# A change to a kernel

A Trainium2 kernel in raw Bass. Each change is traced through the code before it is run; then its result is given, and at the end why.

## The inputs

From the reference program:

~~~python
D_MODEL = 2048
BATCH = 1
SEQ = 256
DEPTH = 1
CHUNK = 64
EPS = 1e-6
GMLP_BLOCK = 128
GMLP_WIDTH = D_MODEL // 2
GMLP_GROUPS = 8
GMLP_GROUP_DIM = GMLP_WIDTH // GMLP_GROUPS
HEAD_DIM = 64
N_Q_HEADS = 16
N_KV_HEADS = 4
GQA_GROUP = N_Q_HEADS // N_KV_HEADS
WINDOW = 128
WINDOW_CHUNKS = WINDOW // CHUNK
Q_WIDTH = N_Q_HEADS * HEAD_DIM
KV_WIDTH = N_KV_HEADS * HEAD_DIM
N_BUCKETS = 32
MAX_DISTANCE = 128
D_FF = 4 * D_MODEL
CONV_WIDTH = 3
OFF_U = 0
OFF_V = OFF_U + GMLP_WIDTH
OFF_Q = OFF_V + GMLP_WIDTH
OFF_K = OFF_Q + Q_WIDTH
OFF_KV = OFF_K + KV_WIDTH
OFF_GA = OFF_KV + KV_WIDTH
OFF_GB = OFF_GA + D_MODEL
IN_COLS = OFF_GB + D_MODEL
kernel_name = "hybrid_gmlp_swa_sink_block"
_drawn_inputs = setup_inputs
def setup_inputs(seed: int = 0) -> dict:
    key = jax.random.key(seed)
    ks = jax.random.split(key, 20)
    f32 = jnp.float32
    nrm = lambda k, shp, sc: jax.random.normal(k, shp, f32) * sc
    return {
        "x": nrm(ks[0], (BATCH, SEQ, D_MODEL), 1.0),
        "ln_pre_mix": 1.0 + nrm(ks[1], (D_MODEL,), 0.05),
        "w_in": nrm(ks[2], (D_MODEL, IN_COLS), D_MODEL ** -0.5),
        "ln_v_g": 1.0 + nrm(ks[3], (GMLP_WIDTH,), 0.05),
        "ln_v_b": nrm(ks[4], (GMLP_WIDTH,), 0.02),
        "w_spatial": nrm(ks[5], (GMLP_GROUPS, GMLP_BLOCK, GMLP_BLOCK), GMLP_BLOCK ** -0.5),
        "b_spatial": 1.0 + nrm(ks[6], (GMLP_GROUPS, GMLP_BLOCK), 0.1),
        "rel_bias": nrm(ks[7], (N_BUCKETS, N_Q_HEADS), 0.2),
        "sinks": nrm(ks[8], (N_Q_HEADS,), 0.5),
        "w_a_out": nrm(ks[9], (GMLP_WIDTH, D_MODEL), GMLP_WIDTH ** -0.5),
        "w_b_out": nrm(ks[10], (Q_WIDTH, D_MODEL), Q_WIDTH ** -0.5),
        "w_o": nrm(ks[11], (D_MODEL, D_MODEL), D_MODEL ** -0.5),
        "ln_post_mix": 1.0 + nrm(ks[12], (D_MODEL,), 0.05),
        "ln_pre_ffn": 1.0 + nrm(ks[13], (D_MODEL,), 0.05),
        "w_up": nrm(ks[14], (D_MODEL, 2 * D_FF), D_MODEL ** -0.5),
        "conv_w": nrm(ks[15], (CONV_WIDTH, 2 * D_FF), CONV_WIDTH ** -0.5),
        "w_down": nrm(ks[16], (D_FF, D_MODEL), D_FF ** -0.5),
        "ln_post_ffn": 1.0 + nrm(ks[17], (D_MODEL,), 0.05),
    }
def setup_inputs(seed=0):
    import zlib
    import numpy as np
    out = dict(_drawn_inputs(seed))
    spreads = {}
    factors = {'ln_v_b': 5.617, 'sinks': 8.0}
    for name, (base, spread) in spreads.items():
        noise = np.random.default_rng([zlib.crc32(name.encode()), seed]).standard_normal(out[name].shape)
        drawn = base * np.exp(spread * noise) if base else spread * noise
        out[name] = __import__('jax').numpy.asarray(drawn.astype(out[name].dtype))
    for name, factor in factors.items():
        out[name] = (out[name] * factor).astype(out[name].dtype)
    return out
~~~

## The kernel

This version passes the check below. Parts that the changes do not touch are left out, as marked.

~~~python
import math
from contextlib import ExitStack
import concourse.bass as bass
from concourse import mybir
ALU = mybir.AluOpType
ACT = mybir.ActivationFunctionType
AX = mybir.AxisListType
F32 = mybir.dt.float32
F32R = mybir.dt.float32r
P = 128
S = 256
T = S // P
D = 2048
KD = D // P
# ... lines 15 to 30 left out
UNIT = 2048
HALF = UNIT // 2
RAW = 4
RING = 4
GC = 256
SW = 1024
STORED = FF // GC - 2
# ... lines 38 to 45 left out
N_WO = N_Y + 2 * 2 * D // GC
# ... lines 47 to 56 left out
def block_program(nc, x, x_t, pre_gains, w_in, ln_v_g, ln_v_b, w_spatial, b_spatial, rel_bias, sinks, w_a_out, w_b_out,
# ... lines 58 to 65 left out
    with ExitStack() as ctx:
        def sb(name, shape, dt=F32):
            return ctx.enter_context(nc.sbuf_tensor(name, shape, dt))
        def sem(name):
            return ctx.enter_context(nc.semaphore(name))
        raw = sb("raw", [P, RAW, UNIT])
        w_hi = sb("w_hi", [P, RING, HALF], F32R)
        w_lo_padded = sb("w_lo", [P, RING, HALF + P], F32R)
        w_lo = w_lo_padded[:, :, 0:HALF]
        w_lo_shifted = [w_lo_padded[:, slot, 2:2 + HALF] for slot in range(RING)]
        actT = sb("actT", [P, KD, 2, S], F32R)
# ... lines 77 to 140 left out
        forms = actT[:].rearrange("p k a s -> p (k a s)")
        B1, B2, BT, BLK = 0, 512, 1536, 512
        b_hi, b_lo = forms[:, 0:7 * BLK], forms[:, 7 * BLK:14 * BLK]
        s_hi, s_lo = forms[:, 7168:7680], forms[:, 7680:8192]
        a_hi, a_lo = a_parts[:, 0, :], a_parts[:, 1, :]
        pair_hi, pair_lo = b_hi[:, 0:2 * BLK], b_lo[:, 0:2 * BLK]
        b22_parts = ((b_hi[:, 2 * BLK:BT], b_lo[:, 2 * BLK:BT]), (forms[:, 14 * BLK:15 * BLK], forms[:, 15 * BLK:16 * BLK]))
# ... lines 148 to 157 left out
        def two(v):
            return v.rearrange("p (b c) -> p b c", b=2)
        def quarters(block):
            return block.rearrange("p (a b c) -> p a b c", a=2, b=2)
# ... lines 162 to 168 left out
        raw_landed = [sem(f"raw_landed{i}") for i in range(RAW)]
# ... lines 170 to 182 left out
        hi_ready = sem("hi_ready")
        lo_ready = sem("lo_ready")
        half_used = sem("half_used")
        copied = sem("copied")
        summed = sem("summed")
# ... lines 188 to 238 left out
        form_summed = sem("form_summed")
        form_hi = sem("form_hi")
        form_lo = sem("form_lo")
# ... lines 242 to 254 left out
        x_lo_landed = [sem(f"x_lo_landed{i}") for i in range(RING // 2)]
# ... lines 256 to 259 left out
        LAST_SQ, LAST_SUM = (22, 23), (24, 25)
# ... lines 261 to 267 left out
        SUMS, HALVES_HI = 7, 5
        class Sweep:
            def __init__(self, index, start, units, sevens, src, sums, s123, s4, p_bank, behind=None, block_sums=None):
                self.index, self.start, self.units, self.sevens = index, start, units, sevens
                self.src, self.sums, self.s123, self.s4, self.p_bank = src, sums, s123, s4, p_bank
                self.stored = FIRST[0] if index == 1 else 0
                self.block_sums = sums if block_sums is None else block_sums
                self.place = behind.place + 2 * (behind.units - len(behind.sevens)) if behind else 0
                self.ring_start = behind.ring_start if behind else start
                self.middle = range(sevens[0], sevens[-1] + 1)
                self.left = range(sevens[-1] + 1, units)
                self.done = (behind.done if behind else []) + [start + 2 * u + j + 1 for u in range(units)
                                                               if u not in sevens for j in range(2)]
                self.sevens_done = start + 2 * sevens[-1] + 2
        WO_SEVENS = (3, 5)
        wo_sweep = Sweep(0, N_WO, KD // 2, WO_SEVENS, gates, wo_sums, wo_s123, wo_s4, 0)
        down0 = Sweep(1, N_DOWN, FF // P // 2, DOWN_SEVENS[0], ffT, yn[0], None, None, 0)
        down1 = Sweep(2, N_DOWN + FF // P, FF // P // 2, DOWN_SEVENS[1], ffT, yn[1], None, None, 4, behind=down0, block_sums=sums1)
        FORMS = (0, len(WO_SEVENS), len(WO_SEVENS) + len(DOWN_SEVENS[0]))
        class Unit:
            def __init__(self, sweep, u):
                self.sweep = sweep
                self.k = 2 * u
                self.before = sweep.start + 2 * u
                self.slot = u % RAW
                self.landed = 16 * (self.before // 2 // RAW + 1)
                sevens = [x for x in sweep.sevens if x < u]
                self.forms = FORMS[sweep.index] + len(sevens)
                self.place = sweep.place + 2 * (u - len(sevens))
                self.freed = sweep.start + 2 * (sevens[-1] + 1 if sevens else 0)
                self.seven = u in sweep.sevens
                self.first = u == sweep.sevens[0]
                self.last = u == sweep.sevens[-1]
                self.early_sums = self.first or self.seven and u - 2 not in sweep.sevens
            def free_at(self, j):
                place = self.place + j
                return self.sweep.done[place - RING] if place >= RING else self.sweep.ring_start + place - RING + 1
        WO_SUMS, WO_HALVES, DOWN_SUMS, DOWN_HI, DOWN_LO = SUMS * FORMS[1], HALVES_HI * FORMS[1], 3, 4, 3
        class DownUnit(Unit):
# ... lines 307 to 312 stand in the diff
                used = [w.start + 2 * v + 2 for w in (down0, down1) for v in w.sevens]
                self.part_free = used[n - 2] if n > 1 else N_DOWN
                self.last_seven_done = used[n - 1] if n else N_DOWN
                self.pair = self.place % RING // 2
                before = [Unit(w, v) for w in (down0, down1)[:sweep.index] for v in range(w.stored, STORED)
                          if v not in w.sevens and (w is not sweep or v < u)]
                self.x_lo_at = 16 * (1 + sum(v.place % RING // 2 == self.pair for v in before))
        CONV = 6
        YS = 3
        def head_at(i):
            return i // REP * REP + i % 2 * 2 + i % REP // 2
        def att_base(kv, n):
            return kv * sum(ATT) + n * ATT[0]
        block = ctx.enter_context(nc.Block())
        @block.sync
        def _(sp):
            def load(m, slot, src):
                if not (isinstance(m, int) and m == 0):
                    sp.wait_ge(lo_ready, 8 * m + (2 * slot - 6))
                dst = raw[:, slot, :].rearrange("p (k c) -> p k c", k=src.shape[1])
                sp.dma_start(dst, src).then_inc(raw_landed[slot], 16)
            def load_x(i):
                k0, k1 = XPIECES[i]
# ... lines 336 to 343 left out
            for c in range(2):
                sp.dma_start(raw[:, 0, c * 512:(c + 1) * 512], w_in[:, 0, OFF_V + c * 512:OFF_V + (c + 1) * 512])\
                  .then_inc(first_half_landed[c], 16)
            load_x(1)
            for c, landed in enumerate((second_half_landed, raw_landed[0])):
                sp.dma_start(raw[:, 0, HALF + c * 512:HALF + (c + 1) * 512],
                             w_in[:, 1, OFF_V + c * 512:OFF_V + (c + 1) * 512]).then_inc(landed, 16)
            for k, landed in ((2, third_half_landed), (3, raw_landed[1])):
                load_x(k)
                sp.dma_start(raw[:, 1, k % 2 * HALF:(k % 2 + 1) * HALF], w_in[:, k, OFF_V:OFF_V + SW]).then_inc(landed, 16)
# ... lines 354 to 380 left out
            for s in range(RAW):
                sp.wait_ge(lo_ready, N_UP + 2 * s - 6)
                both = w_up[:, 4 * s:4 * s + 4, :].rearrange("p k (g c) -> p g k c", g=2)[:, :, :, 0:GC]
                sp.dma_start(raw[:, s, :].rearrange("p (g k c) -> p g k c", g=2, k=4), both).then_inc(raw_landed[s], 16)
# ... lines 385 to 395 left out
            def load_token_forms(unit):
                parts = token_forms[unit.k // 2, :, :]
                if unit.seven:
                    if unit.part_landed > 16:
                        sp.wait_ge(half_used, unit.part_free)
                    sp.dma_start(s_parts[:, unit.part, :].bitcast(F32), parts[:, P:12 * P]).then_inc(s_parts_landed[unit.part], 16)
# ... lines 402 to 405 left out
            for sweep in (down0, down1):
                for u in range(sweep.units):
                    unit = DownUnit(sweep, u)
                    sp.wait_ge(lo_ready, unit.before - 6)
                    sp.dma_start(raw[:, unit.slot, :].rearrange("p (k c) -> p k c", k=2),
                                 w_down[:, unit.k:unit.k + 2, (sweep.index - 1) * SW:sweep.index * SW])\
                      .then_inc(raw_landed[unit.slot], 16)
# ... lines 413 to 418 left out
            sp.wait_ge(lo_ready, down1.sevens_done)
# ... lines 420 to 442 left out
        def _(act):
            def split(m, h, fresh=False, free=None):
                if fresh and h == 2:
                    act.wait_ge(third_half_landed, 16)
                else:
                    act.wait_ge(raw_landed[h // 2], 16 * m + 16)
                if not fresh:
                    act.wait_ge(half_used, 8 * m + (h - RING + 1 if free is None else free))
                act.activation(w_hi[:, h % RING, :], raw[:, h // 2, h % 2 * HALF:(h % 2 + 1) * HALF], ACT.Copy)\
                   .then_inc(hi_ready, 1)
            def split_xs(m, h, src, free=None):
                act.wait_ge(half_used, 8 * m + (h - RING + 1 if free is None else free))
                act.activation(xs[:, 0, h % RING, :], src, ACT.Copy)
                split(m, h, free=free)
            def copy_out(g, bank, used):
                act.wait_ge(half_used, used)
                if not (isinstance(g, int) and g == 0):
                    act.wait_ge(summed, g)
# ... lines 461 to 466 left out
            def split_rows(which, before, quarter):
                for k in range(4 * quarter, 4 * quarter + 4):
                    act.wait_ge(tr_done, before + k + 1)
                    act.activation(actT[:, k, 0, :], ps[:, 4 + k % 4, 0:S], ACT.Copy, scale=gvec[:, which, k:k + 1])\
                       .then_inc(hi_split, 1)
            def split_early(m, h):
                act.wait_ge(raw_landed[h // 2], 16 * m + 16)
                act.activation(early_hi[h], raw[:, h // 2, h % 2 * HALF:(h % 2 + 1) * HALF], ACT.Copy).then_inc(hi_ready, 1)
            def split_first_rows(which, before, t):
                tokens = slice(t * P, (t + 1) * P)
                for k in range(4):
                    act.wait_ge(tr_done, before + 4 * t + k + 1)
# ... lines 479 to 482 left out
            def root(col, t, before):
                act.wait_ge(ms_done, before + t + 1)
# ... lines 485 to 491 left out
            for c, ready in enumerate((first_columns_ready, hi_ready)):
                act.wait_ge(first_half_landed[c], 16)
                act.activation(w_hi[:, 0, c * 512:(c + 1) * 512], raw[:, 0, c * 512:(c + 1) * 512], ACT.Copy).then_inc(ready, 1)
            for c, (landed, ready) in enumerate(((second_half_landed, first_columns_ready), (raw_landed[0], hi_ready))):
                act.wait_ge(landed, 16)
# ... lines 497 to 620 left out
            def y_turn(i, first=False):
                m = i + N_Y // 8
                g = 4 * i + G_Y
                for h in range(8):
# ... lines 625 to 642 left out
                    if h == (4 if first else 3):
                        if first:
                            act.wait_ge(scaled, G_Y)
                        for off in (0, KD):
                            part = gates[:, bass.ds(4 * i + off, 4), :]
                            act.activation(part, part, ACT.Sigmoid).then_inc(sig_done, 1)
# ... lines 649 to 652 left out
            y_turn(0, first=True)
            with act.Fori(1, (N_WO - N_Y) // 8) as i:
                y_turn(i)
            def round_given(unit):
                block = raw[:, unit.slot, :]
                act.wait_ge(raw_landed[unit.slot], unit.landed)
                act.wait_ge(half_used, unit.freed)
                act.activation(b_hi[:, B2:BT], block[:, 2 * BLK:4 * BLK], ACT.Copy).then_inc(form_hi, 1)
                act.activation(b_hi[:, B1:B2], block[:, 0:BLK], ACT.Copy).then_inc(form_hi, 1)
                act.activation(a_hi, given(unit), ACT.Copy).then_inc(form_hi, 1)
            def round_sums(unit):
                n = SUMS * unit.forms
                sums = unit.sweep.sums
                act.wait_ge(form_summed, n + 2)
                act.activation(b_hi[:, BT:BT + 2 * BLK], sums[:, 0, :], ACT.Copy).then_inc(form_hi, 1)
                act.wait_ge(form_summed, n + 6)
                act.activation(s_hi[:, 0:3 * P], unit.sweep.s123, ACT.Copy)
                act.activation(s_hi[:, 3 * P:4 * P], unit.sweep.s4, ACT.Copy).then_inc(form_hi, 1)
                act.wait_ge(form_summed, n + 7)
                act.activation(b_hi[:, BT + 2 * BLK:BT + 4 * BLK], sums[:, 1, :], ACT.Copy).then_inc(hi_ready, 2)
            def b_half(unit, j):
                slot = (unit.place + j) % RING
                act.wait_ge(half_used, unit.free_at(j))
# ... lines 676 to 687 stand in the diff
            def round_block_sums(unit):
                sums = unit.sweep.block_sums
                act.wait_ge(form_summed, unit.summed + 1)
                if unit.turn:
                    act.wait_ge(middle_products_done, unit.turn)
                act.activation(b_hi[:, BT:BT + 2 * BLK], sums[:, 0, :], ACT.Copy).then_inc(form_hi, 1)
                act.wait_ge(form_summed, unit.summed + 3)
                act.wait_ge(half_used, unit.last_seven_done)
                act.activation(b_hi[:, BT + 2 * BLK:BT + 4 * BLK], sums[:, 1, :], ACT.Copy).then_inc(hi_ready, 2)
            def middle(sweep, behind_first=None):
                for u in sweep.middle:
                    unit = Unit(sweep, u) if sweep is wo_sweep else DownUnit(sweep, u)
                    if unit.seven and sweep is wo_sweep:
# ... lines 701 to 712 stand in the diff
                act.activation(sweep.sums[:, 1, 0:BLK], ps[:, sweep.p_bank, :], ACT.Copy).then_inc(u_copied, 1)
            act.wait_ge(br_lo, 4)
            for t in range(T):
                act.dma_start(x2[:, t, :], x[t * P:(t + 1) * P, :]).then_inc(x2_landed[t], 16)
            act.dma_start(gain, ln_post_mix.partition_broadcast(P)).then_inc(small["gain"], 16)
            for h in range(2 * WO_SEVENS[0]):
                b_half(Unit(wo_sweep, h // 2), h % 2)
                if h == 1:
                    copy_out(G_UP - 2, 0, N_WO - 2)
                if h == 3:
                    copy_out(G_UP - 1, 2, N_WO)
            act.wait_ge(y_step, YS * D // GC)
            middle(wo_sweep)
            for h in range(wo_sweep.left[0] * 2, KD):
                if h == KD - 1:
                    copy_p1(wo_sweep)
                b_half(Unit(wo_sweep, h // 2), h % 2)
            for i in range(2):
                m = N_WO // 8 + 2 + i
                for h in range(8):
                    split_xs(m, h, gates[:, 8 * i + h, :])
                    if i == 0 and h == 3:
                        for t in range(T):
# ... lines 736 to 780 left out
            def up_turn(it, forms=True, first_forms=False):
                m = it + N_UP // 8
                for h in range(8):
                    split(m, h)
                    if forms and h == 2:
# ... lines 786 to 791 left out
            up_turn(1, forms=False)
# ... lines 793 to 838 left out
        def _(dve):
            def split(m, h, shifted=True):
                dve.wait_ge(hi_ready, 8 * m + (h + 1))
                lo = w_lo_shifted[h % RING] if shifted else w_lo[:, h % RING, :]
                dve.tensor_tensor(lo, raw[:, h // 2, h % 2 * HALF:(h % 2 + 1) * HALF],
                                  w_hi[:, h % RING, :].bitcast(F32), ALU.subtract).then_inc(lo_ready, 1)
            def split_xs(m, h, src):
                dve.wait_ge(hi_ready, 8 * m + (h + 1))
                dve.tensor_tensor(xs[:, 1, h % RING, :], src, xs[:, 0, h % RING, :].bitcast(F32), ALU.subtract)
                split(m, h, shifted=False)
            def add_out(g, bank, dst):
                dve.wait_ge(copied, g + 1)
                dve.tensor_tensor(dst, ps[:, bank:bank + 2, 0:S], lo_part, ALU.add).then_inc(summed, 1)
            def add_scaled(g, bank, dst):
                add_out(g, bank, dst)
                dve.wait_ge(summed, g + 1)
# ... lines 855 to 859 left out
            def recip(col, t, before):
                dve.wait_ge(rt_done, before + t + 1)
                dve.reciprocal(stat[:, RECIP + col + t:RECIP + col + t + 1], stat[:, ROOT + col + t:ROOT + col + t + 1])\
                   .then_inc(rs_done, 1)
                dve.wait_ge(rs_done, before + t + 1)
            def split_x(k):
# ... lines 866 to 869 left out
                dve.scalar_tensor_tensor(out=actT[:, k, 1, :], in0=xT[:, k, :], scalar=gvec[:, 0, k:k + 1],
                                         in1=actT[:, k, 0, :].bitcast(F32), op0=ALU.mult,
                                         op1=ALU.subtract).then_inc(lo_split, 1)
            def split_rows(which, before, quarter):
                for k in range(4 * quarter, 4 * quarter + 4):
                    dve.wait_ge(hi_split, before + k + 1)
                    dve.scalar_tensor_tensor(out=actT[:, k, 1, :], in0=ps[:, 4 + k % 4, 0:S],
                                             scalar=gvec[:, which, k:k + 1], in1=actT[:, k, 0, :].bitcast(F32),
                                             op0=ALU.mult, op1=ALU.subtract).then_inc(lo_split, 1)
            def split_early(m, h):
                dve.wait_ge(hi_ready, 8 * m + (h + 1))
                dve.tensor_tensor(early_lo[h], raw[:, h // 2, h % 2 * HALF:(h % 2 + 1) * HALF],
                                  early_hi[h].bitcast(F32), ALU.subtract).then_inc(lo_ready, 1)
            def split_first_rows(which, before, t):
                tokens = slice(t * P, (t + 1) * P)
                for k in range(4):
                    dve.wait_ge(hi_split, before + 4 * t + k + 1)
                    dve.scalar_tensor_tensor(out=actT[:, k, 1, tokens], in0=ps[:, 4 + k, tokens],
                                             scalar=gvec[:, which, k:k + 1], in1=actT[:, k, 0, tokens].bitcast(F32),
                                             op0=ALU.mult, op1=ALU.subtract).then_inc(lo_split, 1)
# ... lines 890 to 992 left out
            def gate_turn(kv, n, first=False):
# ... lines 994 to 1028 left out
                dve.tensor_tensor(sc, sc, spread(TOP), ALU.subtract).then_inc(att, 1)
                dve.tensor_tensor(soft[:, SHIFT, :], sink[:, heads], soft[:, TOP, :], ALU.subtract).then_inc(att, 1)
# ... lines 1031 to 1057 left out
            def branch(g, bank, c, which, is_out=False):
                done = YS * c
                if which == 0:
                    if not is_out:
                        add_out(g, bank, ysum)
                    dve.wait_ge(summed, g + 1)
                    dve.tensor_tensor(yprod, ysum, gates[:, bass.ds(2 * c, 2), :], ALU.mult).then_inc(y_step, 1)
                else:
                    dve.wait_ge(y_step, done + 1)
                    add_out(g, bank, ysum)
                    dve.wait_ge(summed, g + 1)
# ... lines 1069 to 1071 left out
            def y_turn(i, first=False):
                m = i + N_Y // 8
                g = 4 * i + G_Y
                for h in range(8):
                    if first and h in (1, 3):
                        for q in (h - 1, h):
                            dve.wait_ge(br_hi, q + 1)
                            src = uT[:, 4 * q:4 * q + 4, :] if q < 2 else qT[:, 4 * q - G8:4 * q - G8 + 4, :]
                            dve.tensor_tensor(actT[:, 4 * q:4 * q + 4, 1, :], src,
                                              actT[:, 4 * q:4 * q + 4, 0, :].bitcast(F32), ALU.subtract)\
# ... lines 1082 to 1103 left out
            def sweep_out(bank, t, dst, gains, ready, count):
                dve.wait_ge(ready, count)
                dve.tensor_tensor(two(dst), ps[:, bank + 2 * t:bank + 2 * t + 2, :], two(gains), ALU.mult)\
                   .then_inc(sw_out, 1)
            def sum_forms(unit, done):
                n = SUMS * unit.forms
                sweep = unit.sweep
                block = raw[:, unit.slot, :]
                t13, t2, t4 = two(sweep.sums[:, 0, :]), sweep.sums[:, 1, 0:BLK], sweep.sums[:, 1, BLK:2 * BLK]
                b21, b22 = block[:, 2 * BLK:3 * BLK], block[:, 3 * BLK:4 * BLK]
# ... lines 1114 to 1116 left out
                dve.wait_ge(lo_ready, done)
                dve.wait_ge(raw_landed[unit.slot], unit.landed)
                dve.tensor_tensor(s1, a21, a22, ALU.add).then_inc(form_summed, 1)
                dve.tensor_tensor(t13, quarters(block)[:, :, 1, :], quarters(block)[:, 0, :, :], ALU.subtract).then_inc(form_summed, 1)
                dve.wait_ge(form_summed, n + 1)
                dve.tensor_tensor(s2, s1, a11, ALU.subtract).then_inc(form_summed, 1)
                dve.tensor_tensor(s3, a11, a21, ALU.subtract).then_inc(form_summed, 1)
                dve.wait_ge(form_summed, n + 2)
                dve.tensor_tensor(t2, b22, sweep.sums[:, 0, 0:BLK], ALU.subtract).then_inc(form_summed, 1)
                dve.wait_ge(form_summed, n + 3)
                dve.tensor_tensor(sweep.s4, a12, s2, ALU.subtract).then_inc(form_summed, 1)
                dve.wait_ge(form_summed, n + 5)
                dve.tensor_tensor(t4, b21, t2, ALU.subtract).then_inc(form_summed, 1)
            def sum_blocks(unit, done):
                sums = unit.sweep.block_sums
                block = raw[:, unit.slot, :]
                t2, t4 = sums[:, 1, 0:BLK], sums[:, 1, BLK:2 * BLK]
                b21, b22 = block[:, 2 * BLK:3 * BLK], block[:, 3 * BLK:4 * BLK]
                dve.wait_ge(lo_ready, done)
                dve.wait_ge(raw_landed[unit.slot], unit.landed)
                dve.tensor_tensor(two(sums[:, 0, :]), quarters(block)[:, :, 1, :], quarters(block)[:, 0, :, :], ALU.subtract)\
                   .then_inc(form_summed, 1)
                dve.wait_ge(form_summed, unit.summed + 1)
                dve.tensor_tensor(t2, b22, sums[:, 0, 0:BLK], ALU.subtract).then_inc(form_summed, 1)
                dve.wait_ge(form_summed, unit.summed + 2)
                dve.tensor_tensor(t4, b21, t2, ALU.subtract).then_inc(form_summed, 1)
            def rest(lo, full, hi):
                return dve.tensor_tensor(lo, full, hi.bitcast(F32), ALU.subtract)
            def rest_of_given(unit):
                n = HALVES_HI * unit.forms
                dve.wait_ge(form_hi, n + 1)
                rest(b_lo[:, B2:BT], raw[:, unit.slot, 2 * BLK:4 * BLK], b_hi[:, B2:BT]).then_inc(form_lo, 1)
                dve.wait_ge(form_hi, n + 2)
                rest(b_lo[:, B1:B2], raw[:, unit.slot, 0:BLK], b_hi[:, B1:B2]).then_inc(form_lo, 1)
                dve.wait_ge(form_hi, n + 3)
                rest(a_lo, given(unit), a_hi).then_inc(form_lo, 1)
            def rest_of_sums(unit):
                n = HALVES_HI * unit.forms
                sweep = unit.sweep
                dve.wait_ge(form_hi, n + 4)
                rest(b_lo[:, BT:BT + 2 * BLK], sweep.sums[:, 0, :], b_hi[:, BT:BT + 2 * BLK]).then_inc(form_lo, 1)
                dve.wait_ge(form_hi, n + 5)
                rest(s_lo[:, 0:3 * P], sweep.s123, s_hi[:, 0:3 * P])
                rest(s_lo[:, 3 * P:4 * P], sweep.s4, s_hi[:, 3 * P:4 * P]).then_inc(form_lo, 1)
# ... lines 1161 to 1193 stand in the diff
                rest(xs[:, 1, slot, :], unit.sweep.src[:, unit.k + j, :], xs[:, 0, slot, :])
                rest(w_lo[:, slot, :], raw[:, unit.slot, j * HALF:(j + 1) * HALF], w_hi[:, slot, :]).then_inc(lo_ready, 1)
            def middle(sweep):
                for u in sweep.middle:
                    unit, after = Unit(sweep, u), Unit(sweep, u + 1)
                    if unit.seven:
                        if not unit.early_sums:
                            sum_forms(unit, unit.before)
                        rest_of_given(unit)
                        rest_of_sums(unit)
                    else:
                        if after.early_sums:
                            sum_forms(after, unit.before)
                        b_half(unit, 0)
                        b_half(unit, 1)
            def sum_products(sweep):
                u, n = sweep.sums, 4 * sweep.index
                p5, p6, p7 = (ps[:, sweep.p_bank + q, :] for q in (1, 2, 3))
                dve.wait_ge(u_copied, sweep.index + 1)
                dve.tensor_tensor(u[:, 1, BLK:SW], p6, u[:, 1, 0:BLK], ALU.add).then_inc(u_summed, 1)
                dve.wait_ge(u_summed, n + 1)
                dve.tensor_tensor(u[:, 0, 0:BLK], p7, u[:, 1, BLK:SW], ALU.add).then_inc(u_summed, 1)
                dve.tensor_tensor(u[:, 1, BLK:SW], p5, u[:, 1, BLK:SW], ALU.add).then_inc(u_summed, 1)
                dve.wait_ge(u_summed, n + 2)
                dve.tensor_tensor(u[:, 0, BLK:SW], p5, u[:, 0, 0:BLK], ALU.add).then_inc(u_summed, 1)
            def add_sums(sweep, used):
                dve.wait_ge(half_used, used)
                dve.wait_ge(u_summed, 4 * sweep.index + 4)
                for t in range(T):
                    part = two(sweep.sums[:, t, :])
                    dve.tensor_tensor(part, ps[:, 4 + 2 * t:6 + 2 * t, :], part, ALU.add).then_inc(c_summed, 1)
            for h in range(2 * WO_SEVENS[0]):
                unit = Unit(wo_sweep, h // 2)
                if h == 2 * WO_SEVENS[0] - 1:
                    sum_forms(Unit(wo_sweep, WO_SEVENS[0]), unit.before + 1)
                b_half(unit, h % 2)
# ... lines 1230 to 1234 left out
            middle(wo_sweep)
            for h in range(wo_sweep.left[0] * 2, KD):
                if h == KD - 1:
                    sum_products(wo_sweep)
                b_half(Unit(wo_sweep, h // 2), h % 2)
            for i in range(2):
                m = N_WO // 8 + 2 + i
                for h in range(8):
                    split_xs(m, h, gates[:, 8 * i + h, :])
                    if i == 0 and h == 3:
                        add_sums(wo_sweep, 8 * m)
# ... lines 1246 to 1251 left out
            def residual(piece, t, parts=1):
# ... lines 1253 to 1258 left out
                for c0 in range(piece * XC, (piece + 1) * XC, width):
                    part = x1[:, t, c0:c0 + width]
                    dve.scalar_tensor_tensor(out=part, in0=part,
# ... lines 1262 to 1267 left out
            def first_columns_mean(sweep_col, i, sq_count, tot_count):
                dve.wait_ge(sq_done, sq_count)
                part = stat[:, LAST_SUM[i]:LAST_SUM[i] + 1]
                dve.tensor_tensor(part, stat[:, sweep_col + 1:sweep_col + 2], stat[:, sweep_col + T + 1:sweep_col + T + 2],
                                  ALU.add).then_inc(tot_done, 1)
                dve.wait_ge(tot_done, tot_count)
                dve.tensor_scalar(part, part, 1.0 / D, EPS, ALU.mult, ALU.add).then_inc(tot_done, 1)
# ... lines 1275 to 1318 left out
            def conv(g, local, it, src, dst, tile0):
                done = CONV * local
                dve.wait_ge(summed, g + 1)
# ... lines 1322 to 1358 left out
            def sum_tokens(it):
# ... lines 1360 to 1366 left out
                dve.tensor_tensor(s3, a11, a21, ALU.subtract).then_inc(tokens_summed, 1)
                dve.wait_ge(tokens_summed, 4 * it - 7)
                dve.tensor_tensor(s2, s1, a11, ALU.subtract).then_inc(tokens_summed, 1)
                dve.wait_ge(tokens_summed, 4 * it - 5)
                dve.tensor_tensor(s4, a12, s2, ALU.subtract).then_inc(tokens_summed, 1)
            def rest_of_tokens(it):
                dve.wait_ge(tokens_hi, 2 * it - 2)
                dve.tensor_tensor(st_x_lo, ffT[:, bass.ds(2 * it - 4, 2), :], st_x_hi.bitcast(F32), ALU.subtract)
                dve.tensor_tensor(st_s_lo, token_sums[:], st_s_hi.bitcast(F32), ALU.subtract).then_inc(tokens_lo, 1)
# ... lines 1376 to 1394 left out
            def rest_of_u():
                for t in range(T):
                    dve.wait_ge(u_rounded, t + 1)
                    dve.tensor_tensor(u_lo[:, t * SW:(t + 1) * SW], yn[1][:, t, :],
                                      u_hi[:, t * SW:(t + 1) * SW].bitcast(F32), ALU.subtract).then_inc(u_rest, 1)
# ... lines 1400 to 1434 left out
            def result(t, sweep, outs, c0=0, c1=SW):
                dve.wait_ge(sw_out, outs)
                part = x1[:, t, sweep * SW + c0:sweep * SW + c1]
# ... lines 1438 to 1456 left out
        def _(pe):
# ... lines 1458 to 1463 left out
            def half_a(m, h, k0, bank, rows_before):
                early = h < EARLY
                hi, lo = (early_hi[h], early_lo[h]) if early else (w_hi[:, h % RING, :], w_lo[:, h % RING, :])
                pe.wait_ge(hi_ready, 8 * m + (h + 1))
# ... lines 1468 to 1472 left out
                pe.wait_ge(lo_ready, 8 * m + (h + 1))
# ... lines 1474 to 1478 left out
            def wide_of_tile(m, h, t, columns, bank, rows_before):
                tokens = slice(t * P, (t + 1) * P)
                pe.wait_ge(hi_ready, 8 * m + (h + 1))
# ... lines 1482 to 1491 left out
            def narrow_early(m, h, columns, bank):
                pe.wait_ge(lo_ready, 8 * m + (h + 1))
# ... lines 1494 to 1498 left out
            def pair_a(m, h0, k0, k_first, k_last, bank, lo_first=False, branch_lo=False, wide_next=False):
                def run_hi(signal):
                    for h in (h0, h0 + 1):
                        pe.wait_ge(hi_ready, 8 * m + (h + 1))
# ... lines 1503 to 1511 left out
                def run_lo(signal):
                    for h in (h0, h0 + 1):
                        pe.wait_ge(lo_ready, 8 * m + (h + 1))
# ... lines 1515 to 1531 left out
            def half_b(ready, slot, bank, first, last):
                x_hi, x_lo = xs[:, 0, slot, :], xs[:, 1, slot, :]
                pe.wait_ge(lo_ready, ready)
# ... lines 1535 to 1543 left out
            def last_halves(m, between=None, products=None):
                def tile(t, h, columns):
                    tokens = slice(t * P, (t + 1) * P)
                    slot = h % RING
# ... lines 1548 to 1552 left out
                for h in range(4, 8):
                    if products and h == 7:
                        products()
                    pe.wait_ge(lo_ready, 8 * m + (h + 1))
# ... lines 1557 to 1565 left out
            def half_v(k):
                slot = k % RING
# ... lines 1568 to 1571 left out
                else:
                    pe.wait_ge(lo_split, k + 1)
                    pe.wait_ge(hi_ready, k + 1)
                for xpart, wpart in ((x_hi, w_hi), (x_lo, w_hi), (x_hi, w_lo)):
                    if wpart is w_lo:
                        pe.wait_ge(lo_ready, k + 1)
                    elif k < 2 and xpart is x_lo:
                        pe.wait_ge(lo_split, k + 1)
                    for c in range(2):
                        if k < 2 and c == 1 and xpart is x_hi and wpart is w_hi:
                            pe.wait_ge(hi_ready, k + 1)
# ... lines 1583 to 1588 left out
            def bank_free(g):
                if not (isinstance(g, int) and g < 2):
                    pe.wait_ge(summed, g - 1)
# ... lines 1592 to 1677 left out
            for kv in range(HKV):
                for n in range(T):
                    j = 2 * kv + n
                    after = {5: lambda: gate_and_probs(kv, n)}
                    if n == 0:
                        after[1] = lambda: scores_and_values(kv)
                    elif kv == HKV - 1:
                        after[7] = lambda: values(kv)
                    group_turn(j + N_GATE // 8, 2 * j + G_GATE, after)
# ... lines 1687 to 1694 left out
            def b_turn(m, bank, halves, first=False, last=False):
                for h in halves:
                    half_b(8 * m + (h + 1), h % RING, bank, first and h == 0, last and h == 7)
            def seven_products(unit):
                p_bank, c_bank = unit.sweep.p_bank, 4 - unit.sweep.p_bank
                down = unit.sweep is not wo_sweep
                given_hi, given_lo, sums_hi, sums_lo = a_hi, a_lo, s_hi, s_lo
                if down:
                    given_hi = a_parts[:, unit.part, :]
                    parts = s_parts[:, unit.part, :]
                    given_lo, sums_hi, sums_lo = parts[:, 0:3 * P], parts[:, 3 * P:7 * P], parts[:, 7 * P:11 * P]
                def a_given(q):
                    return given_hi[:, q * P:(q + 1) * P], given_lo[:, q * P:(q + 1) * P]
                def a_sum(q):
                    return sums_hi[:, q * P:(q + 1) * P], sums_lo[:, q * P:(q + 1) * P]
                def b(at):
                    return b_hi[:, at:at + BLK], b_lo[:, at:at + BLK]
                def together(products):
                    for x_part, y_part in ((0, 0), (0, 1), (1, 0)):
                        for x, y, bank, alone in products:
                            ins = pe.matmul(ps[:, bank, :], x[x_part], y[y_part],
                                            start=(unit.first and alone and x_part + y_part == 0),
                                            stop=(unit.last and alone and x_part == 1))
                    return ins
                p1 = (a_given(0), b(B1), p_bank, True)
                p2 = (a_given(2), b(B2), c_bank + 2, False)
                p3 = (a_sum(3), b22_parts[unit.part] if down else b(B2 + BLK), c_bank + 3, False)
                p4 = (a_given(1), b(BT + 3 * BLK), c_bank, False)
                p5 = (a_sum(0), b(BT), p_bank + 1, True)
                p6 = (a_sum(1), b(BT + 2 * BLK), p_bank + 2, True)
                p7 = (a_sum(2), b(BT + BLK), p_bank + 3, True)
# ... lines 1726 to 1732 stand in the diff
                pe.wait_ge(form_lo, unit.lo + 3 if down else HALVES_HI * unit.forms + 5)
                middles = together((p3, p5, p7))
                if down:
                    middles.then_inc(middle_products_done, 1)
                pe.wait_ge(lo_ready, unit.before + 2)
                together((p4, p6)).then_inc(half_used, 2)
            def ordinary(unit, j, first=False, last=False):
                if unit.sweep is not wo_sweep and unit.stored and j == 0:
                    pe.wait_ge(x_lo_landed[unit.pair], unit.x_lo_at)
                half_b(unit.before + j + 1, (unit.place + j) % RING, 4 - unit.sweep.p_bank, first, last)
            def middle(sweep):
                for u in sweep.middle:
                    unit = Unit(sweep, u) if sweep is wo_sweep else DownUnit(sweep, u)
                    if unit.seven:
                        seven_products(unit)
                    else:
                        ordinary(unit, 0)
                        ordinary(unit, 1)
            for h in range(2 * WO_SEVENS[0]):
                ordinary(Unit(wo_sweep, h // 2), h % 2, first=h == 0)
            pe.wait_ge(summed, G_UP)
            middle(wo_sweep)
            for h in range(wo_sweep.left[0] * 2, KD):
                ordinary(Unit(wo_sweep, h // 2), h % 2, last=h == KD - 1)
# ... lines 1757 to 1791 left out
            for place in range(2, 8):
                half_a(m, place, place // 2 * 4, place % 2 * 2, KD + 4)
                if place in (2, 4):
                    turn_rows(place // 2 + 1)
# ... lines 1796 to 1798 left out
            def add_products():
                pe.wait_ge(u_rest, T)
                for part in (u_hi, u_lo):
                    for bank in range(4):
                        pe.matmul(ps[:, bank, :], ident_r, part[:, bank * BLK:(bank + 1) * BLK], start=False, stop=False)
            for h in range(2 * FIRST[0]):
                ordinary(DownUnit(down0, h // 2), h % 2, first=h == 0)
            pe.wait_ge(summed, G_END)
            middle(down0)
            for h in range(down0.left[0] * 2, FF // P):
                ordinary(DownUnit(down0, h // 2), h % 2, last=h == FF // P - 1)
            pe.wait_ge(u_summed, 8)
            for h in range(2 * FIRST[1]):
                ordinary(DownUnit(down1, h // 2), h % 2, first=h == 0)
            pe.wait_ge(c_summed, 2 * T)
            middle(down1)
# ... lines 1815 to 1852 left out
~~~

## The check

Each version is built for the chip and then run in the instruction-level simulator with its race detector on. The run must end, and the outputs must be finite and agree with the reference within bounds. A version can fail by a data race, a semaphore race, a deadlock, NaN or inf, wrong values, a read of memory that it has not written, or a refusal by the build. The simulator fills memory that was never written with NaN and refuses most reads of bytes that still belong to an earlier tile.

## Change 1, to the kernel above

~~~diff
--- before.py
+++ after.py
@@ -307,6 +307,8 @@
             def __init__(self, sweep, u):
                 super().__init__(sweep, u)
                 self.stored = sweep.stored <= u < STORED
+                self.second = self.seven and u - 1 in sweep.sevens and u + 1 in sweep.middle and u + 1 not in sweep.sevens
+                self.behind_second = not self.seven and u in sweep.middle and u - 1 in sweep.sevens and u - 2 in sweep.sevens
                 n = self.forms - FORMS[1]
                 self.summed, self.hi, self.lo = WO_SUMS + DOWN_SUMS * n, WO_HALVES + DOWN_HI * n, WO_HALVES + DOWN_LO * n
                 self.turn, self.part, self.part_landed = n, n % 2, 16 * (n // 2 + 1)
@@ -676,12 +678,14 @@
                 act.activation(xs[:, 0, slot, :], unit.sweep.src[:, unit.k + j, :], ACT.Copy)
                 act.wait_ge(raw_landed[unit.slot], unit.landed)
                 act.activation(w_hi[:, slot, :], raw[:, unit.slot, j * HALF:(j + 1) * HALF], ACT.Copy).then_inc(hi_ready, 1)
-            def round_given_blocks(unit):
+            def round_given_blocks(unit, between=None):
                 block = raw[:, unit.slot, :]
                 act.wait_ge(raw_landed[unit.slot], unit.landed)
                 act.wait_ge(half_used, unit.part_free)
                 act.activation(b22_parts[unit.part][0], block[:, 3 * BLK:4 * BLK], ACT.Copy).then_inc(form_hi, 1)
                 act.activation(a_parts[:, unit.part, :], given(unit), ACT.Copy).then_inc(form_hi, 1)
+                if between:
+                    between()
                 if unit.turn:
                     act.wait_ge(first_products_done, unit.turn)
                 act.activation(two(pair_hi), quarters(block)[:, :, 0, :], ACT.Copy).then_inc(form_hi, 1)
@@ -701,12 +705,14 @@
                         round_given(unit)
                         round_sums(unit)
                     elif unit.seven:
-                        round_given_blocks(unit)
+                        after = DownUnit(sweep, u + 1)
+                        round_given_blocks(unit, between=(lambda: b_half(after, 0)) if unit.second else None)
                         round_block_sums(unit)
                         if unit.first and behind_first:
                             behind_first()
                     else:
-                        b_half(unit, 0)
+                        if sweep is wo_sweep or not unit.behind_second:
+                            b_half(unit, 0)
                         b_half(unit, 1)
             def copy_p1(sweep):
                 act.wait_ge(half_used, sweep.sevens_done)
@@ -1161,33 +1167,72 @@
                 dve.wait_ge(hi_ready, unit.before + 2)
                 rest(b_lo[:, BT + 2 * BLK:BT + 4 * BLK], sweep.sums[:, 1, :], b_hi[:, BT + 2 * BLK:BT + 4 * BLK])\
                     .then_inc(lo_ready, 2)
-            def rest_of_given_blocks(unit):
-                block = raw[:, unit.slot, :]
-                dve.wait_ge(form_hi, unit.hi + 3)
-                rest(two(pair_lo), quarters(block)[:, :, 0, :], two(pair_hi)).then_inc(form_lo, 1)
-                rest(b22_parts[unit.part][1], block[:, 3 * BLK:4 * BLK], b22_parts[unit.part][0]).then_inc(form_lo, 1)
-            def rest_of_block_sums(unit):
-                sums = unit.sweep.block_sums
-                dve.wait_ge(form_hi, unit.hi + 4)
-                rest(b_lo[:, BT:BT + 2 * BLK], sums[:, 0, :], b_hi[:, BT:BT + 2 * BLK]).then_inc(form_lo, 1)
-                dve.wait_ge(hi_ready, unit.before + 2)
-                rest(b_lo[:, BT + 2 * BLK:BT + 4 * BLK], sums[:, 1, :], b_hi[:, BT + 2 * BLK:BT + 4 * BLK])\
-                    .then_inc(lo_ready, 2)
+            def stored_half(unit, j):
+                slot = (unit.place + j) % RING
+                dve.wait_ge(hi_ready, unit.before + j + 1)
+                rest(w_lo[:, slot, :], raw[:, unit.slot, j * HALF:(j + 1) * HALF], w_hi[:, slot, :]).then_inc(lo_ready, 1)
             def stored_unit(unit):
                 for j in range(2):
-                    slot = (unit.place + j) % RING
-                    dve.wait_ge(hi_ready, unit.before + j + 1)
-                    rest(w_lo[:, slot, :], raw[:, unit.slot, j * HALF:(j + 1) * HALF], w_hi[:, slot, :]).then_inc(lo_ready, 1)
+                    stored_half(unit, j)
+            def half_behind_second(unit, seven):
+                slot = unit.place % RING
+                dve.wait_ge(hi_ready, seven.before + 1)
+                rest(w_lo[:, slot, :], raw[:, unit.slot, 0:HALF], w_hi[:, slot, :]).then_inc(lo_ready, 1)
+            def block_differences(unit, previous):
+                block = raw[:, unit.slot, :]
+                dve.wait_ge(form_lo, previous.lo + 3)
+                dve.wait_ge(raw_landed[unit.slot], unit.landed)
+                dve.tensor_tensor(two(unit.sweep.block_sums[:, 0, :]), quarters(block)[:, :, 1, :], quarters(block)[:, 0, :, :],
+                                  ALU.subtract).then_inc(form_summed, 1)
+            def second_difference(unit, previous):
+                sums = unit.sweep.block_sums
+                dve.wait_ge(form_summed, unit.summed + 1)
+                dve.wait_ge(lo_ready, previous.before + 2 + previous.second)
+                dve.tensor_tensor(sums[:, 1, 0:BLK], raw[:, unit.slot, 3 * BLK:4 * BLK], sums[:, 0, 0:BLK], ALU.subtract)\
+                   .then_inc(form_summed, 1)
+            def rest_of_second_block(unit):
+                dve.wait_ge(form_hi, unit.hi + 1)
+                rest(b22_parts[unit.part][1], raw[:, unit.slot, 3 * BLK:4 * BLK], b22_parts[unit.part][0]).then_inc(form_lo, 1)
+            def last_difference(unit):
+                sums = unit.sweep.block_sums
+                dve.wait_ge(form_summed, unit.summed + 2)
+                dve.tensor_tensor(sums[:, 1, BLK:2 * BLK], raw[:, unit.slot, 2 * BLK:3 * BLK], sums[:, 1, 0:BLK], ALU.subtract)\
+                   .then_inc(form_summed, 1)
+            def rest_of_pair(unit):
+                dve.wait_ge(form_hi, unit.hi + 3)
+                rest(two(pair_lo), quarters(raw[:, unit.slot, :])[:, :, 0, :], two(pair_hi)).then_inc(form_lo, 1)
+            def rest_of_first_sums(unit):
+                dve.wait_ge(form_hi, unit.hi + 4)
+                rest(b_lo[:, BT:BT + 2 * BLK], unit.sweep.block_sums[:, 0, :], b_hi[:, BT:BT + 2 * BLK]).then_inc(form_lo, 1)
+            def rest_of_second_sums(unit):
+                dve.wait_ge(hi_ready, unit.before + 2)
+                rest(b_lo[:, BT + 2 * BLK:BT + 4 * BLK], unit.sweep.block_sums[:, 1, :], b_hi[:, BT + 2 * BLK:BT + 4 * BLK])\
+                    .then_inc(lo_ready, 2)
             def down_middle(sweep):
+                previous = None
                 for u in sweep.middle:
-                    unit = DownUnit(sweep, u)
-                    if not unit.seven:
-                        stored_unit(unit)
+                    unit, after = DownUnit(sweep, u), DownUnit(sweep, u + 1)
+                    if unit.seven:
+                        if unit.first:
+                            rest_of_second_block(unit)
+                        else:
+                            second_difference(unit, previous)
+                            rest_of_second_block(unit)
+                            last_difference(unit)
+                        rest_of_pair(unit)
+                        rest_of_first_sums(unit)
+                        if after.seven:
+                            block_differences(after, unit)
+                        if unit.second:
+                            half_behind_second(after, unit)
+                        rest_of_second_sums(unit)
+                        previous = unit
                     else:
-                        if not unit.first:
-                            sum_blocks(unit, unit.before)
-                        rest_of_given_blocks(unit)
-                        rest_of_block_sums(unit)
+                        if not unit.behind_second:
+                            stored_half(unit, 0)
+                        if after.seven:
+                            block_differences(after, previous)
+                        stored_half(unit, 1)
             def b_half(unit, j):
                 slot = (unit.place + j) % RING
                 dve.wait_ge(hi_ready, unit.before + j + 1)
@@ -1726,7 +1771,7 @@
                 if down:
                     pe.wait_ge(form_hi, unit.hi + 3)
                     pe.wait_ge(s_parts_landed[unit.part], unit.part_landed)
-                pe.wait_ge(form_lo, unit.lo + 1 if down else HALVES_HI * unit.forms + 3)
+                pe.wait_ge(form_lo, unit.lo + 2 if down else HALVES_HI * unit.forms + 3)
                 firsts = together((p1, p2))
                 if down:
                     firsts.then_inc(first_products_done, 1)
~~~

### Trace

1. Hunks in order.
 - `DownUnit` gains `second` and `behind_second`, both booleans.
 - ACT `round_given_blocks` gains `between`, run after the `b22_parts` and `a_parts` roundings.
 - ACT `middle` passes `b_half(after, 0)` as `between` for a `second` unit and drops that half from the unit behind it. This touches `xs`, `w_hi` and `hi_ready`.
 - DVE: `rest_of_given_blocks` and `rest_of_block_sums` become seven small functions. `down_middle` is reordered, touching `block_sums`, `b_lo`, `w_lo`, `form_summed`, `form_lo` and `lo_ready`.
 - PE: the first `form_lo` wait goes from `unit.lo + 1` to `unit.lo + 2`.

2. Do the two flags pair up? `second(u)` needs u and u-1 in sevens, and u+1 in `middle` but not a seven. `behind_second(u+1)` needs u+1 in `middle` and not a seven, with u and u-1 sevens. These are the same condition. Every half moved into `between` is therefore dropped once behind it, on ACT and on DVE alike. `DOWN_SEVENS` is left out, but a run of three also pairs, on its third member.

3. `hi_ready` counts. Take a second seven B with `before` = b and the ordinary unit O behind it with `before` = b+2. Earlier units bring `hi_ready` to b. ACT then adds 1 (O half 0: b+1), 2 (`round_block_sums`: b+3) and 1 (O half 1: b+4).
 - `half_behind_second` waits for `seven.before + 1` = b+1, met by O's half 0.
 - `rest_of_second_sums` waits for b+2. The value steps from b+1 to b+3, so only the increment of 2 meets it.
 - `stored_half(O, 1)` waits for b+2+1+1 = b+4.
 All three waits mean what they should. The increments come from one engine, whose queue the Trainium skill calls strict FIFO.

4. `lo_ready` counts. DVE adds 1 (O half 0: b+1), 2 (B: b+3) and 1 (O half 1: b+4). PE's `seven_products` waits for b+2, first met at b+3, after B's last rest. `ordinary(O, 0)` waits for b+3 and `ordinary(O, 1)` for b+4. Both are correct.

5. Can SP overwrite a raw slot too early? The load of unit v waits for `lo_ready` at `v.before - 6`, which is two past the `before` of unit v-4. If v-4 is B, that is b+2, met at b+3 after DVE's last read of B's block. ACT's reads of that block precede it through `form_hi`. If v-4 is O, it is b+4, after both halves. If v-4 is the seven A just before B, it is b, reached only by A's own increment of 2. `down1.sevens_done` concerns the last seven, which is never `second` because u+1 lies outside `middle`.

6. Does ACT hang on the early half? `b_half(O, 0)` waits for `half_used` at `free_at(0)`, which is `done[place - RING]`: an ordinary half four places back, issued by PE before the adjacent sevens A and B. It also waits for O's raw block, whose load needs `lo_ready` at `O.before - 6` = b-4, reached before A starts. Neither wait rests on A or B. SP's token loads sit in the same queue; the printed one waits for `part_free`, the seven two back. The rest (lines 402 to 405 and 413 to 418) is left out.

7. Are the slots safe? `half_behind_second` writes `w_lo[:, slot]` with `slot = unit.place % RING`, the slot `b_half` uses at j=0. ACT passed `half_used` for that slot before signalling b+1, so the old PE reads are over. The seven's own operands lie in `forms`, apart from `w_lo`.

8. `form_lo` per seven: `rest_of_second_block` 1, `rest_of_pair` 2, `rest_of_first_sums` 3, equal to `DOWN_LO`. The order is swapped: b22 now precedes the pair. `p1` and `p2` read `b_lo` at B1 and B2, the pair, so PE needs 2, and the changed wait says 2. `p3`, `p5` and `p7` wait for 3, which covers b22 and the first sums.

9. Are the rewritten `b_lo` parts free? `rest_of_second_block` now waits only for `hi + 1` instead of `hi + 3`. ACT gave that signal after `act.wait_ge(half_used, unit.part_free)`, the end of the seven two back, the last user of that part. The pair still waits for `hi + 3`, behind `first_products_done`. The first sums wait for `hi + 4`, behind `middle_products_done`. The last pair waits for `hi_ready`, behind `last_seven_done`. Each overwrite stays guarded.

10. `form_summed` counts. A later seven gets 1 from `block_differences`, 1 from `second_difference` and 1 from `last_difference`. `block_differences` runs when `after.seven`, so it runs once for each seven except the first. For A then B, DVE issues `block_differences(B)` between `rest_of_first_sums(A)` and `rest_of_second_sums(A)`. A's three were already counted, so this is `B.summed + 1`. The first seven's sums come from a `sum_blocks` call outside the printed lines; its definition stays in place.

11. Does `block_differences(B)` destroy sums still needed? It writes `sums[:, 0]`. ACT's read of A's copy ended by `form_hi` at `A.hi + 4`, which DVE waited for. DVE's own read ends at `form_lo` `previous.lo + 3`, waited for explicitly. The reader `t2` finished earlier: `last_difference` waits for `summed + 2`, and ACT waits for further sums. Raw data is covered by the `raw_landed` wait.

12. And `sums[:, 1]`? `second_difference(B)` waits for `previous.before + 2 + previous.second`. With a plain A that is the end of `rest_of_second_sums(A)`; with a second A it is b+3, the same point. ACT's read of that half came before `hi_ready`, on which that rest waited. `last_difference` writes the upper part behind the same wait, with `summed + 2` for its input.

13. Could DVE and ACT lock each other? For B, ACT needs `first_products_done`, then `form_summed` +1, which DVE has already given, then +3. DVE reaches +3 after `hi + 1` only, before it waits for `hi + 3`. PE's products of A need A's rests, all issued on DVE before any of B's waits, apart from `block_differences(B)` ahead of `rest_of_second_sums(A)`. That one needs only B's raw load, gated at `B.before - 6`. No cycle is formed.

14. Edges. At the last middle trip `after` is the unit past the last seven, so it is not a seven; its constructor indexes `used` at n-1 and n-2, in range. `previous` is None only until the first trip, and `middle` starts at `sevens[0]`, which is `first`. The lambda is called within the same iteration. The new vector operands are the old slices, fp32 or F32R in SBUF, so their legality is unchanged. Left-out callers of the two deleted functions cannot be seen.

15. Weighing: no count, overwrite or cycle fails in the printed lines. The riskiest new access is `block_differences` writing `sums[:, 0, :]` ahead of the previous seven's last rest; `dve.wait_ge(form_lo, previous.lo + 3)` closes it. The forecast is a pass, with the unseen token loads and callers as the remaining doubt.

Verdict before the run: it passes the check (chance of passing: 89 in 100).

### Result

The version passed the check. It also gave the right result on a Trainium2 chip.

## Why change 1 passed

A near version failed with a data race:

~~~text
RaceCondition: Single-core race (core 0)
READ(actT) without proper synchronization with prior op WRITE(actT) which is DVE instruction #1523, but this READ is only synchronized with DVE instructions through #1522.
Prior Instruction I-3906 : DVE TensorTensor wait:S[form_hi]>=13 out=[dt.float32r@actT_set+3584:[[8192, 128], [1, 1024]]] in=[dt.float32@raw_set+6144:[[8192, 128], [1024, 2], [1, 512]], dt.float32@actT_set:[[8192, 128], [1, 1024]]] op=AluOpType.subtract  update:S[form_lo]++1
[cut]
~~~

From that version to this one:

~~~diff
--- before.py
+++ after.py
@@ -1772,5 +1772,5 @@
                     pe.wait_ge(form_hi, unit.hi + 3)
                     pe.wait_ge(s_parts_landed[unit.part], unit.part_landed)
-                pe.wait_ge(form_lo, unit.lo + 1 if down else HALVES_HI * unit.forms + 3)
+                pe.wait_ge(form_lo, unit.lo + 2 if down else HALVES_HI * unit.forms + 3)
                 firsts = together((p1, p2))
                 if down:
~~~

The easiest break was the swapped order of the two `form_lo` increments. The old `rest_of_given_blocks` wrote `two(pair_lo)` first, so PE's `unit.lo + 1` covered it. Now `rest_of_second_block` takes the first increment and `rest_of_pair` the second. `firsts = together((p1, p2))` reads `b(B1)` and `b(B2)`, which lie in the pair, so PE must wait for `unit.lo + 2`. The changed line does.

The near version kept `unit.lo + 1`. Its message names a DVE write waiting for `form_hi` >= 13 at actT+3584. `b_lo` starts at 7 * 512 = 3584, the 1024 columns are `pair_lo`, and 13 is `unit.hi + 3` for the first down seven (5 * 2 + 3). So the write is `rest_of_pair`, DVE #1523. The read was ordered only through #1522, likely `rest_of_second_block`. The printed part does not name the reader; it is likely a `p1` or `p2` matmul.

The rule comes from the code and the message: where a write increments the counted semaphore, a wait on that semaphore covers the write only if it reaches that write's own increment, so reordering increments moves the count. The other early writes hold too: `dve.wait_ge(form_lo, previous.lo + 3)` and `dve.wait_ge(lo_ready, previous.before + 2 + previous.second)` guard the sums. The near version on a chip: not run.

The trace in hindsight. The forecast was right. Step 8 decided it: b22 counts 1, the pair 2, and PE needs 2.

Step 12 is false in "with a second A it is b+3": the value is `A.before + 3`; an ordinary unit lies between A and the next seven, so it is at most b-1.

Step 13 is false in "needs only B's raw load": `block_differences` also waits for `previous.lo + 3`. "after `hi + 1` only" is false too: `second_difference` also waits for `lo_ready`. DVE's own earlier increments meet both, so the conclusion stands.

Step 1 is false in "become seven small functions": the two deleted functions become four, and `block_differences`, `second_difference` and `last_difference` replace the `sum_blocks` call.

Step 7 is false in "The seven's own operands lie in `forms`": only the block side does. For a down seven, PE takes the token side from `a_parts` and `s_parts`, whose definitions are left out.

Steps 6, 10 and 14 leaned on left-out lines: the token loads, the first seven's `sum_blocks` call and callers of the deleted functions. The pass settles them for the simulator run.

To carry over. When a change reorders producers that increment one counted semaphore, recount each consumer's wait against the increment of the bytes that it reads.
